# A change to a kernel

A Trainium2 kernel in raw Bass. Each change is traced through the code before it is run; then its result is given, and at the end why.

## The inputs

From the reference program:

~~~python
D_MODEL = 1024
BATCH = 1
SEQ = 512
DEPTH = 2
GRID_W = 64
CTX_LEN = 256
HEAD_DIM = 64
GROUP_W = D_MODEL // 4
N_HEADS = GROUP_W // HEAD_DIM
N_KV_HEADS = N_HEADS // 2
GQ = N_HEADS // N_KV_HEADS
KV_W = N_KV_HEADS * HEAD_DIM
IN_W = 5 * GROUP_W + 2 * (GROUP_W + 2 * KV_W)
SHORT_CONV = 3
CONF_CONV = 31
WINDOW = 128
Q_BLOCK = 128
N_EXPERTS = 16
EXPERT_FF = D_MODEL
CAPACITY_FACTOR = 2
ROPE_THETA = 10000.0
EPS = 1e-6
DEPTH_2 = 1
GDN_HEADS = 4
GDN_HEAD_DIM = 128
GDN_WIDTH = GDN_HEADS * GDN_HEAD_DIM
CONV_WIDTH = 4
CHUNK = 64
SWA_HEADS = 8
SWA_HEAD_DIM = 64
SWA_WIDTH = SWA_HEADS * SWA_HEAD_DIM
DILATED_CONFIGS = ((128, 1), (512, 4), (2048, 16))
BAND_BLOCK = 128
MIX_WIDTH = GDN_WIDTH + SWA_WIDTH
IN_SIZES = (3 * GDN_WIDTH, GDN_WIDTH, GDN_HEADS, GDN_HEADS, SWA_WIDTH, SWA_WIDTH, SWA_WIDTH)
IN_COLS = sum(IN_SIZES)
IN_SPLITS = tuple(int(c) for c in np.cumsum(IN_SIZES)[:-1])
D_FF = 2816
FFN_CONV_WIDTH = 3
RMS_EPS = 1e-6
L2_EPS = 1e-6
def setup_inputs(seed=0):
    out = dict(first_inputs(seed))
    for name, value in second_inputs(seed + 1).items():
        if name != "x":
            out[name + "_2"] = value
    return out
def setup_inputs(seed=0):
    import zlib
    import numpy as np
    out = dict(_drawn_inputs(seed))
    spreads = {}
    factors = {'ada_b': 2.932,
     'norm1_g': 6.313,
     'norm2_g': 6.537,
     'conv_b_b': 64.0,
     'conv_ln_g': 200.0,
     'conv_ln_b': 200.0,
     'sink': 8.0,
     'q_norm_g': 57.565,
     'k_norm_g': 179.969,
     'final_g': 4.461,
     'ln1_2': 3.564,
     'gdn_norm_2': 6.349,
     'ln2_2': 11.122,
     'ln_f_2': 21.485}
    for name, (base, spread) in spreads.items():
        noise = np.random.default_rng([zlib.crc32(name.encode()), seed]).standard_normal(out[name].shape)
        drawn = base * np.exp(spread * noise) if base else spread * noise
        out[name] = __import__('jax').numpy.asarray(drawn.astype(out[name].dtype))
    for name, factor in factors.items():
        out[name] = (out[name] * factor).astype(out[name].dtype)
    return out
~~~

## The kernel

This version passes the check below. Parts that the changes do not touch are left out, as marked.

~~~python
import numpy as np
import concourse.bass as bass
from concourse import mybir
from contextlib import ExitStack
F32 = mybir.dt.float32
F32R = mybir.dt.float32r
U32 = mybir.dt.uint32
ALU = mybir.AluOpType
ACT = mybir.ActivationFunctionType
AX = mybir.AxisListType
D = 1024
# ... lines 12 to 18 stand in the diff
V_C, V_CC = 0, 8
V_L = 16
V_ADA, V_N1, V_N2, V_CA, V_CB, V_CBB, V_LG, V_LB, V_LN = 0, 48, 56, 64, 70, 132, 134, 136, 138
V_LN1, V_LN2, V_CQ, V_FC = V_L + 2 * V_LN, V_L + 2 * V_LN + 8, V_L + 2 * V_LN + 16, V_L + 2 * V_LN + 64
NVEC = V_FC + 66
R_GDN, R_SINK, R_QK = 0, 128, 136
NROW = R_QK + 768
C_ID, C_ONE, C_MP, C_MN, C_IOTA, C_ROPE, C_LEV, C_CAU = 0, 128, 256, 384, 512, 576, 1088, 1984
C_TOK = 2112
BG_W = 36
NCONST = C_TOK + 6
# ... lines 30 to 50 left out
class Ring:
    def __init__(self, slots, freed):
        self.slots, self.freed, self.i = slots, freed, -1
    def take(self, *free):
        self.i += 1
        k, before = self.slots[self.i % len(self.slots)], {}
# ... lines 57 to 60 left out
        return k, [(done.sem, n) for done, n in before.items()]
def shaped(mem, off, dims):
    n = int(np.prod(dims))
    assert off + n <= mem.shape[1], (off, n)
    v = mem[:, off:off + n]
    if len(dims) == 1:
        return v
# ... lines 68 to 77 stand in the diff
        for k0, nj, c0, cw in halves:
            ld = dict(name=name, lead=lead, row=row + 128 * k0, col=col + c0, nj=nj, cw=cw, at=laid.get(name, 0),
# ... lines 80 to 93 stand in the diff
        for u in units:
            add("ada_w", (l,), 0, 8, u * 512, 512, "raw")
    ada(0, range(4))
    for l in range(2):
        first, start = len(loads), len(steps)
        for c0, cw in ((768, 512), (0, 512), (512, 256)):
            add("w_in", (l,), 0, 8, c0, cw, "f")
        for c0 in (1280, 1792):
# ... lines 102 to 107 left out
        for half in (0, 512):
            add("w_out", (l,), 0, 8, half, 512, "k")
        for e in range(17):
# ... lines 111 to 117 left out
            if e == 0:
                wide = len(loads) - (4 if l else 5)
# ... lines 120 to 122 left out
        for ld in loads[wide:]:
            ld["slots"] = (7, 8, 9, 4, 5, 6, 10, 0, 1, 2, 3) if l else (4, 5, 6, 8, 3, 12, 13, 9, 11, 1, 2, 0)
        for ld in loads[wide - (4 if l else 3):]:
            ld["expert"] = True
        if l == 0:
            last = len(loads)
# ... lines 129 to 131 left out
    for c0 in (0, 512, 1024):
        add("w_in2", (), 0, 8, c0, 512, "f")
    add("w_bg2", (), 0, 8, 0, BG_W, "f")
    for c0 in (2056, 2568):
        add("w_in2", (), 0, 8, c0, 512, "f")
    add("w_in2", (), 0, 8, 3080, 512, "k")
    add("w_in2", (), 0, 8, 1536, 512, "k")
    third, mix = len(loads), len(steps)
# ... lines 140 to 161 stand in the diff
        layer = ld["lead"][0] if "expert" in ld else layer
        if k >= NRING and (k, layer) not in fresh and not k in (4, 5, 6, 10):
            fresh.add((k, layer))
            ld["fresh"] = layer
        last[k] = ld
        for st in ld["steps"]:
# ... lines 168 to 177 stand in the diff
    ahead, done = [], 0
    for used in range(len(steps)):
        now = []
# ... lines 181 to 187 stand in the diff
                break
# ... lines 189 to 195 stand in the diff
    return (max(0, t - 1), min(4, t + 2)) if m == 0 else (0, 4)
def groups(m, t, h):
    b0, b1 = span(m, t)
    return (2 * (b1 - b0 + 2) + 3) // 4
def attention_plan(l, need_ctx):
    T = 6
    items = [(m, t, h) for m in range(2) for t in range(T if need_ctx else 4) for h in (0, 2, 1, 3)]
    parts = [0, 1] if need_ctx else [0]
    units = [(0, u) for u in range(4, 12)] + [(1, u) for u in EARLY] if need_ctx else []
    plan, keys, now = [], [], [0]
# ... lines 206 to 253 left out
    pairs = len(items) // 2
# ... lines 255 to 309 left out
    for _ in later:
# ... lines 311 to 313 left out
    parts = (0, 1) if need_ctx else (0,)
# ... lines 315 to 317 left out
def experts_plan(need_ctx):
    T = 6 if need_ctx else 4
    plan, late, work = [], [], []
    picked, routed, sent, done, given, spreads = set(), set(), [], {}, set(), set()
# ... lines 322 to 372 left out
        for half in range(2):
# ... lines 374 to 387 left out
        for _ in range((2, 0)[q] if need_ctx else (0, 2)[q]):
# ... lines 389 to 433 left out
    plan = []
# ... lines 435 to 488 left out
def program(nc, vecs, rows, frow, heads, consts, hconst, bias, x, ctxt, ada_w, w_in, w_out, router,
            w_gate, w_up, w_down, w_in2, w_bg2, w_out2, w_gate2, w_up2, w_down2, out):
    with ExitStack() as es:
# ... lines 492 to 495 left out
        VEC = sb("VEC", 128, NVEC)
        ROW = sb("ROW", 128, NROW)
        CON = sb("CON", 128, NCONST)
        RT_W = sb("ROUTER", 128, 2, 8, 32)
        X = sb("X", 128, 6, D)
        RING = sb("RING", 128, NRING, 2048)
        with nc.sbuf_tensor("WHL", [128, 2, NQ, 1024], F32R) as WHL:
            WH, WL = WHL[:, 0, :, :], WHL[:, 1, :, :]
        WIDE = sb("WIDE", 128, 3, 2048)
# ... lines 505 to 514 left out
        with nc.sbuf_tensor("AS", [128, 15360], F32R) as AS:
            pass
        AR = sb("AR", 128, 15360)
        with nc.sbuf_tensor("RR", [128, 12288], F32R) as RR:
            pass
        RF = sb("RF", 128, 12288)
        VECY, TM0, TM1 = sb("VECY", 128, 1024)[:, :], sb("TM0", 128, 512)[:, :], sb("TM1", 128, 512)[:, :]
# ... lines 522 to 531 left out
        weights_in = [sem(f"weights_in{i}") for i in range(NRING + 11)]
        P, A, V, G = Done(pe), Done(act), Done(dve), Done(pool)
        N_CONSTS = 16 * 3
        def ar(off, *dims):
            return shaped(AR, off, dims)
        def rf(off, *dims):
            return shaped(RF, off, dims)
        def asp(off, *dims):
# ... lines 540 to 546 stand in the diff
            n = ld["nj"] * ld["cw"]
            return weights_at[ld["name"]][ld["at"]:ld["at"] + 128 * n].rearrange("(p n) -> p n", n=n)
        def landing(ld):
            if ld["slot"] < NRING:
                b = RING[:, ld["slot"], :]
            elif ld["slot"] == NRING:
                b = X[:, 4:6, :].rearrange("p a b -> p (a b)")
            elif ld["slot"] < NRING + 4:
                b = WIDE[:, ld["slot"] - NRING - 1, :]
            else:
                b = (rf(8192, 2048), rf(10240, 2048), ar(4096, 2048), rf(6144, 2048), ar(2048, 2048),
                     *(X[:, t:t + 2, :].rearrange("p a b -> p (a b)") for t in (0, 2)))[ld["slot"] - NRING - 4]
            return b[:, 0:ld["nj"] * ld["cw"]]
        def load_buffer(ld):
# ... lines 561 to 568 stand in the diff
            return PS[:, 512 * k[0]:512 * k[-1] + 512]
        def score(l, i, wl):
# ... lines 571 to 582 left out
        AB, CH, UB, SG = ar(6144, 2, 768), ar(7680, 2, 768), ar(9216, 2, 768), ar(10752, 2, 768)
# ... lines 584 to 634 left out
        HTH2, HTL2 = rr(0, 8, 512), rr(4096, 8, 512)
# ... lines 636 to 645 left out
        WF, XS = WIDE[:, :, :].rearrange("p a b -> p (a b)"), X[:, 4:6, :].rearrange("p a b -> p (a b)")
# ... lines 647 to 656 left out
        RW, NWT = ar(8192, 4, 4, 128), ar(6144, 4, 512)
        ST, VNS, OS = AT[:, 0, :], [AT[:, 1, :], AT[:, 2, :]], [AT[:, 3, :], CMS[0]]
        YAT = rf(2048, 4, 512)
        YH2 = [asp(512 * j, 512) for j in range(4)] + [rr(8192 + 512 * j, 512) for j in range(4)]
# ... lines 661 to 675 stand in the diff
                            ).then_inc(tokens_in[t // 2], 16)
            e.dma_start(X[:, 4:6, :], ctxt.rearrange("(t p) d -> p t d", p=128)).then_inc(tokens_in[2], 16)
            for ld in loads:
                if "consts" in ld:
                    e.dma_start(CON[:, C_MP:NCONST], consts[:, C_MP:NCONST]).then_inc(consts_in, 16)
                    e.dma_start(ROW[:, :], rows.to_broadcast([128, NROW])).then_inc(consts_in, 16)
# ... lines 682 to 699 left out
                if ld["after"] is not None:
                    e.wait_ge(pe, P["w", ld["after"]])
                if ld["before"] is not None:
                    for st in ld["before"]["steps"]:
                        if st["raw"]:
                            e.wait_ge(pe, P["w", st["i"]])
                        elif st["pool"]:
# ... lines 707 to 712 stand in the diff
                        e.wait_ge(sums_out, 16 * 6)
                    elif layer == 0 and ld["slot"] in (9, 11):
# ... lines 715 to 718 left out
                    elif ld["slot"] != NRING:
                        e.wait_ge(pe, P["pv", 1, 31])
                e.dma_start(landing(ld), in_dram(ld)).then_inc(weights_in[ld["slot"]], 16)
            for t in range(4):
                e.wait_ge(dve, V["out", t])
                e.dma_start(out[128 * t:128 * t + 128, :], HN3[:, t, :]).then_inc(stored, 16)
            e.wait_ge(stored, 64)
        def tensor(e):
            todo, freed = iter(steps), {}
            every = Ring([(i,) for i in range(8)], freed)
            def bank(ring, key, *free):
                k, before = ring.take(*free)
                for s, n in before:
                    e.wait_ge(s, n)
                where[key] = k
                return held(*key)
            def weights():
                st = next(todo)
                if st["raw"]:
                    ld = loads[st["load"]]
                    e.wait_ge(weights_in[ld["slot"]], 16 * ld["n"])
                    return st, load_buffer(ld), None
                if st["pool"]:
                    e.wait_ge(pool, G["lo", st["i"]])
                else:
                    e.wait_ge(dve, V["lo", st["i"]])
                return (st, *halves(st))
# ... lines 746 to 750 left out
            def ada(ring, l, u, q):
# ... lines 752 to 759 left out
                st, w, _ = weights()
# ... lines 761 to 763 left out
            def turn_tiles(hn, key, name, free, features=range(8), tiles=range(4)):
                if tiles[0] == 0:
                    for j in features:
                        bank(every, name(j), free(j))
                for t in tiles:
                    e.wait_ge(dve, V["hn", key, t])
                    for j in features:
                        ins = e.transpose(held(*name(j))[:, 128 * t:128 * t + 128], hn[:, t, 128 * j:128 * j + 128], IDN)
                        if t == 3:
                            ins.then_inc(pe, P(name(j)))
# ... lines 774 to 780 left out
            def project(l, need_ctx):
                parts = [(0, 0, 512)] + ([(1, 512, 256)] if need_ctx else [])
# ... lines 783 to 949 left out
            def route(l, need_ctx):
                T = 6 if need_ctx else 4
# ... lines 952 to 992 left out
                def tokens(a, xs, st, w, begin, end):
                    for i in range(4):
                        j, r = st["k0"] + i, 64 * (i % 2)
                        ins = e.matmul(a[r:r + 64, :], xs[:, j, 0:64], w[:, i, :], start=begin and i < 2, stop=end and i > 1)
                    return ins
# ... lines 998 to 1097 left out
            def columns(names, fresh=None, ring=every):
                for c, name in enumerate(names):
                    st, h, lo = weights()
                    o = bank(ring, name[1], (name[0], name[1]))
                    for j in range(8):
                        if c == 0 and fresh is not None:
                            e.wait_ge(dve, V[fresh, j])
                        e.matmul(o, h[:, j, :], HTH2[:, j, :], start=j == 0, stop=False)
                        e.matmul(o, h[:, j, :], HTL2[:, j, :], start=False, stop=False)
                        ins = e.matmul(o, lo[:, j, :], HTH2[:, j, :], start=False, stop=j == 7)
                    ins.then_inc(pe, P(("w", st["i"]), name[1]))
            def tokens(ring, name, on, k, n, hi, lo_, nt=4, steps=1, only=None, held_steps=None):
                held_steps = held_steps or [weights() for _ in range(steps)]
                for t in range(nt) if only is None else (only,):
                    if n == 0:
                        bank(ring, (*name, t), (on, (*name, t)))
                    o, z = held(*name, t), slice(128 * t, 128 * t + 128)
                    for m, (st, h, lo) in enumerate(held_steps):
                        for i in range(2):
                            j = n + 2 * m + i
                            e.matmul(o, hi(j)[:, z], h[:, i, :], start=j == 0, stop=False)
                            e.matmul(o, hi(j)[:, z], lo[:, i, :], start=False, stop=False)
                            ins = e.matmul(o, lo_(j)[:, z], h[:, i, :], start=False, stop=j == k - 1)
                        names = [(*name, t)] if n + 2 * m == k - 2 else []
                        if t == nt - 1:
                            ins.then_inc(pe, P(("w", st["i"]), *names))
                        elif names:
                            ins.then_inc(pe, P(*names))
# ... lines 1126 to 1314 left out
            st, h, lo = weights()
            o = bank(every, ("bg",), (A, ("beta",)), (V, ("graw",)))
            for j in range(8):
                for n, (w, x_) in enumerate(((h, HTH2), (h, HTL2), (lo, HTH2))):
# ... lines 1319 to 1322 left out
            for half in range(2):
                for n in range(4 * (1 - half), 8 - 4 * half, 2):
# ... lines 1325 to 1344 stand in the diff
                for st in next(todo):
                    if st["raw"]:
# ... lines 1347 to 1361 stand in the diff
                elif q == 2:
# ... lines 1363 to 1365 left out
                    e.activation(ROW4, held("ada", l, u), ACT.Copy).then_inc(act, A(("adarow", l, u)))
            def preload(fn, c):
                e.activation(SM[0:1, c:c + 1], CON[0:1, C_ONE:C_ONE + 1], fn)
            def square(dst, key, t, src, c):
                e.activation(dst, src[:, t, :], ACT.Square, accum_out=SM[:, c + t:c + t + 1]).then_inc(act, A(("ss", key, t)))
            def root(key, t, c):
                e.wait_ge(dve, V["ms", key, t])
                e.activation(SM[:, c + t:c + t + 1], SM[:, c + t:c + t + 1], ACT.Sqrt).then_inc(act, A(("rms", key, t)))
            def normalise(dst, key, ready, first=0):
                for t, (sm, n) in enumerate(ready, first):
                    e.wait_ge(sm, n)
                    square(dst[:, t, :], key, t, X, 0)
                    if t > first:
                        root(key, t - 1, 6)
                root(key, first + len(ready) - 1, 6)
# ... lines 1381 to 1395 left out
            def project(l, need_ctx):
                parts = [(0, 0, 512)] + ([(1, 512, 256)] if need_ctx else [])
# ... lines 1398 to 1548 left out
            def route(l, need_ctx):
                T = 6 if need_ctx else 4
# ... lines 1551 to 1648 left out
            def tokens(k):
                for n in range(0, k, 2):
                    weights()
            def columns(names, fin):
                for name in names:
                    weights()
                    fin(name)
# ... lines 1656 to 1802 left out
            for l in range(2):
                need_ctx = l == 0
                T = 6 if need_ctx else 4
# ... lines 1806 to 1854 left out
            e.activation(AZ, AZ, ACT.Exp, scale=-1.0).then_inc(act, A(("gexp",)))
# ... lines 1856 to 1859 left out
            tokens(8)
            tokens(6)
            preload(ACT.Sqrt, 504)
            normalise(HN3, "2c", [(dve, V["mix2", 1, t]) for t in range(4)])
# ... lines 1864 to 1900 stand in the diff
                    weights()
# ... lines 1902 to 1918 left out
            def mean_square(key, t, c=0):
                e.wait_ge(act, A["ss", key, t])
                e.tensor_scalar(SM[:, 6 + t:7 + t], SM[:, t:t + 1], 1.0 / D, EPS, ALU.mult, ALU.add).then_inc(dve, V(("ms", key, t)))
            def scaled(dst, key, t, gain=None):
                rs = SM[:, 6 + t:7 + t]
                e.wait_ge(act, A["rms", key, t])
# ... lines 1925 to 1939 left out
            def normalise(dst, key, n):
                for t in range(n):
                    mean_square(key, t)
                    if t:
                        scaled(dst, key, t - 1)
                scaled(dst, key, n - 1)
# ... lines 1946 to 1951 left out
            def project(l, need_ctx):
                parts = [(0, 0, 512)] + ([(1, 512, 256)] if need_ctx else [])
# ... lines 1954 to 1956 left out
                def convolve_some():
                    for s, tap in pieces[:each]:
                        t0, n = ((0, 512), (512, 256))[s]
# ... lines 1960 to 1967 left out
                        else:
                            j, i = tap
                            d, w = j - 15, vb + V_CB + 2 * j + i
                            lo, hi = max(0, -d), min(n, n - d)
# ... lines 1972 to 2208 left out
            def route(l, need_ctx):
                T = 6 if need_ctx else 4
# ... lines 2211 to 2220 left out
                    e.tensor_copy(PARTS[:, 512:768], held("parts", l, 1)[:, 0:256]).then_inc(dve, V(("parts", l, 1)))
# ... lines 2222 to 2254 left out
                e.tensor_tensor(PO[both, :], PO[both, :], MK[both, :], ALU.mult).then_inc(dve, V(("places", l)))
# ... lines 2256 to 2379 left out
            def tokens(name, k, residual=False, key=None, gain=None, later=0):
                for n in range(0, k - 2 * later, 2):
                    weights()
                if residual:
                    for t in range(4):
                        z = slice(512 * name[-1], 512 * name[-1] + 512)
                        e.wait_ge(pe, P[(*name, t)])
                        e.tensor_tensor(X[:, t, z], held(*name, t), X[:, t, z], ALU.add).then_inc(dve, V((*name, t)))
                        if key and name[-1]:
                            if gain is not None and t == 2:
                                e.wait_ge(rows_in, 32)
                            behind(HN3, key, t, 3, gain)
                for _ in range(later):
                    weights()
# ... lines 2394 to 2484 left out
                        e.tensor_tensor(AT[:, h, :], held("kk", h), WS[h], ALU.mult).then_inc(dve, V(("kkd", h)))
# ... lines 2486 to 2564 left out
            for l in range(2):
                need_ctx = l == 0
                T = 6 if need_ctx else 4
# ... lines 2568 to 2633 left out
            e.tensor_tensor_scan(GR, RESET, GR, 0.0, ALU.mult, ALU.add).then_inc(dve, V(("g",)))
            between()
# ... lines 2636 to 2673 stand in the diff
                rt, src = RTD[t], QKV[:, t, 512 + 64 * h0:512 + 384]
                sv = src.rearrange("p (h d) -> p h d", d=64)
# ... lines 2676 to 2679 left out
                e.tensor_tensor(sv, sv, SSD[:, t, h0:6].unsqueeze(2).to_broadcast([128, 6 - h0, 64]), ALU.mult
                                ).then_inc(pool, G())
                e.wait_ge(pool, G.n)
                e.tensor_tensor(src, src, ROW[:, R_QK + 384 * l + 64 * h0:R_QK + 384 * l + 384], ALU.mult
                                ).then_inc(pool, G())
                e.wait_ge(pool, G.n)
                if t < 4:
                    co = C_ROPE + 128 * t
                    cos = CON[:, co:co + 64].unsqueeze(1).to_broadcast([128, 6, 64])
                    e.tensor_tensor(T1.rearrange("p (h d) -> p h d", d=64), sv, cos, ALU.mult).then_inc(pool, G())
# ... lines 2690 to 2692 left out
                    for b_ in range(2):
                        for a_ in range(2):
                            sn = n5[:, a_, b_, :].unsqueeze(1).to_broadcast([128, 6, 16])
                            e.tensor_tensor(o5[:, :, a_, b_, :], s5[:, :, a_, 1 - b_, :], sn, ALU.mult).then_inc(pool, G())
                e.wait_ge(pool, G.n)
# ... lines 2698 to 2711 left out
            for l in range(2):
                need_ctx = l == 0
                nt = 6 if need_ctx else 4
# ... lines 2715 to 2765 left out
            for what, *k in plan2:
                if what in ("col", "tok", "early"):
                    weights()
                elif what == "values":
# ... lines 2770 to 2772 left out
                    e.tensor_tensor(VTOK[:, t, :, :], VTOK[:, t, :, :], by_token(BC, t), ALU.mult).then_inc(pool, G())
                elif what == "keys":
                    t, = k
                    e.wait_ge(act, A["tok", t, 4])
                    e.tensor_tensor(RW[:, t, :, :], KTOK[:, t, :, :], by_token(BC, t), ALU.mult).then_inc(pool, G())
                    e.wait_ge(pool, G.n)
                    e.wait_ge(act, A["eg",])
                    e.tensor_tensor(RW[:, t, :, :], RW[:, t, :, :], by_token(EG, t), ALU.mult).then_inc(pool, G(("rw", t)))
                elif what == "kdec":
                    t, = k
                    e.wait_ge(act, A["kdc",])
                    e.tensor_tensor(KTOK[:, t, :, :], KTOK[:, t, :, :], by_token(KDC, t), ALU.mult).then_inc(pool, G(("kdec", t)))
                elif what == "causal":
# ... lines 2786 to 2788 left out
                    e.tensor_tensor(d3, d3, cau, ALU.mult).then_inc(pool, G(("causal", h)))
                elif what == "mask":
                    n, h = k
                    mk = CON[:, C_LEV + 128 * n:C_LEV + 128 * n + 128].unsqueeze(1).to_broadcast([128, 4, 128])
                    if n == 1:
                        e.wait_ge(dve, V["qdec", h])
                    else:
                        e.wait_ge(pe, P["cm", n - 1, h])
# ... lines 2797 to 2803 stand in the diff
            done.again()
        block = es.enter_context(nc.Block())
        @block.sync
        def _(e):
            sync(e)
        @block.tensor
        def _(e):
            tensor(e)
        @block.scalar
        def _(e):
            scalar(e)
        @block.vector
        def _(e):
            vector(e)
        @block.gpsimd
        def _(e):
# ... lines 2820 to 2861 left out
def as_loaded(weights):
    loads, size = weight_steps()[0], {}
    for ld in loads:
        size[ld["name"]] = ld["at"] + 128 * ld["nj"] * ld["cw"]
    out = {name: np.empty(size[name], np.float32) for name in weights}
    for ld in loads:
        nj, cw, name = ld["nj"], ld["cw"], ld["name"]
# ... lines 2869 to 2917 left out
~~~

## The check

Each version is built for the chip and then run in the instruction-level simulator with its race detector on. The run must end, and the outputs must be finite and agree with the reference within bounds. A version can fail by a data race, a semaphore race, a deadlock, NaN or inf, wrong values, a read of memory that it has not written, or a refusal by the build. The simulator fills memory that was never written with NaN and refuses most reads of bytes that still belong to an earlier tile.

## Change 1, to the kernel above

~~~diff
--- before.py
+++ after.py
@@ -12,7 +12,8 @@
 NRING = 3
 NQ = 3
 LOOK = 2
-FFN = ((0, 1536), (1536, 2816))
+FFN = ((0, 8), (8, 16), (16, 22))
+SEVEN = (1, 2, 6, 5, 7, 3, 4)
 COLUMNS = (6, 7, 8, 9, 0, 1, 2, 3, 4, 5)
 NEG = -1.0e30
 EPS = 1e-6
@@ -68,10 +69,27 @@
     names = "abcd"[:len(dims)]
     return v.rearrange(f"p ({' '.join(names)}) -> p {' '.join(names)}", **dict(zip(names[1:], dims[1:])))
 EARLY, LATE = (0, 1, 2, 3, 7, 8, 9, 10, 11), (4, 5, 6)
+def ffn_plan():
+    plan = []
+    for part, (t0, t1) in enumerate(FFN):
+        for u in range(t0 // 2, t1 // 2):
+            plan += [("w",), ("gate", 2 * u), ("sum", u, 1), ("sum", u, 2), ("conv", 2 * u)]
+            if u == 0:
+                plan += [("other",), ("operand", 6), ("operand", 5)]
+            plan += [("silu", 2 * u), ("w",), ("gate", 2 * u + 1), ("sum", u, 3), ("sum", u, 4), ("conv", 2 * u + 1)]
+            if u == 0:
+                plan += [("operand", 7), ("operand", 4)]
+            for p in SEVEN:
+                plan += [("w",), ("product", u, p)]
+                plan += {1: [("E", u)], 2: [("silu", 2 * u + 1)], 6: [("U2", u), ("C11", u)], 7: [("UB", u), ("C22", u)],
+                         4: [("UC", u), ("gu", u)]}.get(p, [])
+            plan += [("gh", u), ("gl", u)]
+        plan += [("down", part, 0), ("down", part, 1)]
+    return plan
 def weight_steps():
     loads, steps, laid = [], [], {}
     def add(name, lead, row, nk, col, w, mode):
-        if mode == "f":
+        if mode in "fu":
             halves = [(0, 8, c, min(256, w - c)) for c in range(0, w, 256)]
         else:
             halves = [(k, min(4, nk - k), 0, w) for k in range(0, nk, 4)]
@@ -80,14 +98,20 @@
                       steps=[], slots=(0, 1, 2))
             laid[name] = ld["at"] + 128 * nj * cw
             loads.append(ld)
-            if mode == "raw":
+            sums = {}
+            if mode == "u":
+                k_, c_ = {1: 0, 2: 4, 4: 4}, {1: 0, 2: 0, 4: 128}
+                sums = dict(enumerate({1: 0, 2: 0, 4: 0, 5: 1, 6: 2, 7: 3, 3: 4}[p] for p in SEVEN))
+                parts = [((slice(k_.get(p, 0), k_.get(p, 0) + 4), slice(c_.get(p, 0), c_.get(p, 0) + 128)), 0, 4, 0) for p in SEVEN]
+            elif mode == "raw":
                 parts = [(None, k0, nj, 0)]
             elif mode == "f":
                 parts = [((slice(0, 8), slice(c, min(c + 128, cw))), 0, 8, c0 + c) for c in range(0, cw, 128)]
             else:
                 parts = [((slice(j, j + 2), slice(0, cw)), k0 + j, 2, 0) for j in range(0, nj, 2)]
-            for part, kk, n, cc in parts:
-                st = dict(i=len(steps), load=len(loads) - 1, raw=mode == "raw", part=part, k0=kk, n=n, c0=cc)
+            for m, (part, kk, n, cc) in enumerate(parts):
+                st = dict(i=len(steps), load=len(loads) - 1, raw=mode == "raw", part=part, k0=kk, n=n, c0=cc, sum=sums.get(m, 0),
+                          single=mode == "u", low=mode == "u" and m in (1, 6) or mode == "f" and cc % 256 == 128)
                 ld["steps"].append(st)
                 steps.append(st)
     def ada(l, units):
@@ -140,22 +164,24 @@
     for half in (0, 512):
         for k0 in (512, 0) if half == 0 else (0, 512):
             add("w_out2", (), k0, 4, half, 512, "k")
-    for r0, r1 in FFN:
-        for c0 in range(r0, r1, 512):
-            for wt in ("w_gate2", "w_up2"):
-                add(wt, (), 0, 8, c0, min(512, r1 - c0), "f")
+    last_block, ffn = len(loads), len(steps)
+    for t0, t1 in FFN:
+        for u in range(t0 // 2, t1 // 2):
+            add("w_gate2", (), 0, 8, 256 * u, 256, "f")
+            add("w_up2", (), 0, 8, 256 * u, 256, "u")
+            loads[-1]["unit"] = u
         for half in (0, 512):
-            add("w_down2", (), r0, (r1 - r0) // 128, half, 512, "k")
-    for ld in loads[third:]:
-        ld["slots"] = (0, 1, 2, 3)
+            add("w_down2", (), 128 * t0, t1 - t0, half, 512, "k")
+    for n, ld in enumerate(loads[third:]):
+        ld["slots"] = (0, 1, 2, 3) if n < last_block - third else (0, 1, 2)
     for st in steps[mix:mix + LOOK + 1]:
         st["behind"] = True
     turn, slots, last, count = -1, (), {}, {}
-    q, last_q, nq, wide, split = -1, {}, 0, None, None
+    q, last_q, nq, wide, split = 0, {}, 0, None, None
     layer, fresh = None, set()
     for ld in loads:
         new = ld["slots"] != slots and slots[:3] != ld["slots"][:3]
-        turn, slots = (0 if new or ld is loads[third] else turn + 1), ld["slots"]
+        turn, slots = (0 if new or ld is loads[third] or ld is loads[last_block] else turn + 1), ld["slots"]
         k = slots[turn % len(slots)]
         count[k] = count.get(k, 0) + 1
         ld.update(slot=k, n=count[k], before=last.get(k), after=split if k in (4, 5, 6, 10) else None)
@@ -168,10 +194,12 @@
             if st["raw"]:
                 wide = st["i"] if k in (4, 5, 6) or "expert" in ld and layer == 0 else wide
                 continue
-            q = (q + 1) % NQ
-            st.update(q=q, after=wide, before=last_q.get(q), pool=nq % 2 == 1)
-            split, last_q[q] = st["i"], st
-            nq += 1
+            q = (q if st["single"] else q + q % 2) % (2 * NQ)
+            mine = (q,) if st["single"] else (q, q + 1)
+            st.update(q=q, after=wide, before=max((last_q[h] for h in mine if h in last_q), key=lambda b: b["i"], default=None),
+                      pool=st["low"] if "unit" in ld or ld["name"] == "w_gate2" else nq % 2 == 1)
+            last_q.update({h: st for h in mine})
+            split, q, nq = st["i"], q + len(mine), nq + 1
     next(ld for ld in loads if ld["slot"] == NRING)["rows"] = True
     next(ld for ld in loads if ld["slot"] == NRING and ld["lead"][0])["sums"] = True
     next(ld for ld in loads[third:] if ld["slot"] == NRING)["scratch"] = True
@@ -181,7 +209,7 @@
         if used in (start, mix):
             ahead.append(steps[used:used + LOOK + 1])
             done = used + LOOK + 1
-        while done < len(steps) and done <= used + LOOK:
+        while done < len(steps) and (done <= used + LOOK if done < ffn else steps[done]["before"]["i"] < used):
             if used < mix <= done:
                 break
             if not steps[done]["raw"] and steps[done]["after"] is not None and used <= steps[done]["after"]:
@@ -189,7 +217,8 @@
             now.append(steps[done])
             done += 1
         ahead.append(now)
-    return loads, steps, ahead
+    n = len(ahead) - (len(steps) - ffn)
+    return loads, steps, ahead, ahead[:n] + [[]] + ahead[n:-1]
 def span(m, t):
     if t >= 4:
         return 0, 0
@@ -540,7 +569,7 @@
             return shaped(AS, off, dims)
         def rr(off, *dims):
             return shaped(RR, off, dims)
-        loads, steps, ahead = weight_steps()
+        loads, steps, ahead, low_ahead = weight_steps()
         weights_at = dict(ada_w=ada_w, w_in=w_in, w_out=w_out, w_gate=w_gate, w_up=w_up, w_down=w_down, w_in2=w_in2, w_bg2=w_bg2,
                           w_out2=w_out2, w_gate2=w_gate2, w_up2=w_up2, w_down2=w_down2)
         def in_dram(ld):
@@ -561,8 +590,12 @@
             return landing(ld).rearrange("p (j n) -> p j n", j=ld["nj"])
         def halves(st):
             nj, cw = st["n"], st["part"][1].stop - st["part"][1].start
-            h, lo = WH[:, st["q"], 0:nj * cw], WL[:, st["q"], 0:nj * cw]
+            z = slice(512 * st["q"], 512 * st["q"] + nj * cw)
+            h, lo = (w[:, :, :].rearrange("p a b -> p (a b)")[:, z] for w in (WH, WL))
             return h.rearrange("p (j n) -> p j n", j=nj), lo.rearrange("p (j n) -> p j n", j=nj)
+        def unsplit(st):
+            js, cs = st["part"]
+            return SUMS[st["sum"] - 1] if st["sum"] else load_buffer(loads[st["load"]])[:, js, cs]
         where = {}
         def held(*key):
             k = where.get(key, (0,))
@@ -661,15 +694,21 @@
         YL2 = [asp(4096 + 512 * j, 512) for j in range(4)] + [rr(10240 + 512 * j, 512) for j in range(4)]
         plan2 = second_plan()
         HN3 = ar(11264, 4, 1024)
-        GH, GL = asp(0, 12, 512), asp(6144, 12, 512)
-        GS = [ar(12288 + 512 * i, 512) for i in range(6)]
+        GH, GL = asp(0, 8, 512), asp(4096, 8, 512)
+        GS = [ar(8192 + 1024 * i, 1024) for i in range(3)]
+        XF = ar(0, 8, 512)
+        R11, R12, R21, R22 = (XF[:, 4 * k:4 * k + 4, 256 * t:256 * t + 256] for k in range(2) for t in range(2))
+        TQ = {p: ar(4096 + 1024 * n, 4, 256) for n, p in enumerate((5, 6, 7, 4))}
+        OTHER = {5: (RR, 8192), 6: (RR, 10240), 7: (AS, 11264), 4: (AS, 13312)}
+        OPERAND = {p: tuple(shaped(t, o + 1024 * n, (4, 256)) for n in range(2)) for p, (t, o) in OTHER.items()}
+        OPERAND.update({p: tuple(t[:, 4 * k:4 * k + 4, 256 * h:256 * h + 256] for t in (HTH2, HTL2))
+                        for p, k, h in ((1, 0, 0), (2, 1, 0), (3, 1, 1))})
+        SUMS = [shaped(XS, 512 * i, (4, 128)) for i in range(4)]
+        E1, Q = TM0[:, 0:256], CON[:, C_MP:C_MP + 1792]
+        Q_U2, Q_U4, Q_UB = Q[:, 1024:1280], Q[:, 1280:1536], Q[:, 1280:1792]
+        plan3 = ffn_plan()
         heads2 = [(h, qt) for h in range(8) for qt in range(4)]
         tiles4 = [slice(128 * t, 128 * t + 128) for t in range(4)]
-        def ffn_plan():
-            for part, (r0, r1) in enumerate(FFN):
-                for c0 in range(r0, r1, 512):
-                    nt = min(4, (r1 - c0) // 128)
-                    yield part, r0, [(c0 // 128 + c, (c0 - r0) // 128 + c) for c in range(nt)]
         def sync(e):
             for t in (0, 2):
                 e.dma_start(X[:, t:t + 2, :], x[128 * t:128 * t + 256, :].rearrange("(t p) d -> p t d", p=128)
@@ -707,6 +746,8 @@
                             e.wait_ge(pool, G["lo", st["i"]])
                         else:
                             e.wait_ge(dve, V["lo", st["i"]])
+                    if "unit" in ld["before"]:
+                        e.wait_ge(pool, G["sum", ld["before"]["unit"], 4])
                 if "fresh" in ld:
                     layer = ld["fresh"]
                     if layer == 0 and ld["slot"] in (3, 12, 13):
@@ -1325,20 +1366,38 @@
                     turn = 4 * (1 - half)
                     tokens(every, ("mix2", half), V, 8, n, lambda j: YH2[(j + turn) % 8], lambda j: YL2[(j + turn) % 8])
             tokens(every, ("mix2", 1), V, 8, 4, lambda j: YH2[j], lambda j: YL2[j], 4, 2)
-            turn_tiles(HN3, "2c", lambda j: ("x3T", j), lambda j: (V, ("x3T", j)))
-            for part, r0, pairs in ffn_plan():
-                columns([(V, ("gate", f)) for f, _ in pairs], "x3T")
-                columns([(V, ("gu", f)) for f, _ in pairs])
-                if pairs[-1][0] == FFN[part][1] // 128 - 1:
-                    nf = (FFN[part][1] - r0) // 128
-                    for half in range(2):
-                        last = 4 * (part == half == 1)
-                        for n in range(0, nf - last, 2):
-                            if half == 0:
-                                e.wait_ge(dve, V["gl", r0 // 128 + n + 1])
-                            tokens(every, ("down2", part, half), V, nf, n, lambda j: GH[:, j, :], lambda j: GL[:, j, :])
-                        if last:
-                            tokens(every, ("down2", part, half), V, nf, nf - 4, lambda j: GH[:, j, :], lambda j: GL[:, j, :], 4, 2)
+            turn_tiles(HN3, "2c", lambda j: ("x3T", j), lambda j: (A, ("xf", j)) if j > 1 else (V, ("x3T", j)))
+            places = {1: ("p1", 0), 2: ("pa", 0), 6: ("pa", 256), 5: ("pb", 0), 7: ("pb", 256), 3: ("pc", 0), 4: ("pc", 256)}
+            frees = {1: (A, "E"), 2: (V, "C11"), 5: (V, "C22"), 3: (V, "UC")}
+            for what, *k in plan3:
+                if what == "gate":
+                    columns([(V, ("gate", k[0]))], "x3T" if k[0] == 0 else None)
+                elif what == "product":
+                    u, p = k
+                    st, h, lo = weights()
+                    name, c0 = places[p]
+                    if p in frees:
+                        on, done = frees[p]
+                        bank(every, (name, u), (on, (done, u)))
+                    o = held(name, u)[:, c0:c0 + 256]
+                    if u == 0 and p > 3:
+                        e.wait_ge(dve, V["operand", p])
+                    xh, xl = OPERAND[p]
+                    for j in range(4):
+                        e.matmul(o, h[:, j, :], xh[:, j, :], start=j == 0, stop=False)
+                        e.matmul(o, h[:, j, :], xl[:, j, :], start=False, stop=False)
+                        ins = e.matmul(o, lo[:, j, :], xh[:, j, :], start=False, stop=j == 3)
+                    ins.then_inc(pe, P(("w", st["i"]), ("product", u, p)))
+                elif what == "down":
+                    part, half = k
+                    t0, t1 = FFN[part]
+                    last = 4 * (half and part + 1 == len(FFN))
+                    for n in range(0, t1 - t0 - last, 2):
+                        if half == 0:
+                            e.wait_ge(dve, V["gl", (t0 + n) // 2])
+                        tokens(every, ("down2", part, half), V, t1 - t0, n, lambda j: GH[:, j, :], lambda j: GL[:, j, :])
+                    if last:
+                        tokens(every, ("down2", part, half), V, t1 - t0, t1 - t0 - 4, lambda j: GH[:, j, :], lambda j: GL[:, j, :], 4, 2)
         def scalar(e):
             todo = iter(ahead)
             def weights():
@@ -1347,15 +1406,17 @@
                         continue
                     ld = loads[st["load"]]
                     h, _ = halves(st)
-                    js, cs = st["part"]
                     if st["before"] is not None:
                         e.wait_ge(pe, P["w", st["before"]["i"]])
                     if st["after"] is not None:
                         e.wait_ge(pe, P["w", st["after"]])
                     if "behind" in st:
                         e.wait_ge(dve, V["y2", 7])
-                    e.wait_ge(weights_in[ld["slot"]], 16 * ld["n"])
-                    e.activation(h, load_buffer(ld)[:, js, cs], ACT.Copy).then_inc(act, A(("hi", st["i"])))
+                    if st["sum"]:
+                        e.wait_ge(pool, G["sum", ld["unit"], st["sum"]])
+                    else:
+                        e.wait_ge(weights_in[ld["slot"]], 16 * ld["n"])
+                    e.activation(h, unsplit(st), ACT.Copy).then_inc(act, A(("hi", st["i"])))
             def ada(l, u, q):
                 if q < 2:
                     weights()
@@ -1864,37 +1925,52 @@
             tokens(2)
             e.dma_start(VECY, frow[1:2, :].to_broadcast([128, D])).then_inc(rows_in, 16)
             split2(HTH2, "x3T", V_LN2)
+            for j in range(2, 8):
+                e.wait_ge(dve, V["x3T", j])
+                e.activation(XF[:, j, :], held("x3T", j), ACT.Copy, scale=VEC[:, V_LN2 + j:V_LN2 + j + 1]).then_inc(act, A(("xf", j)))
             preload(ACT.Silu, 504)
-            slot = 0
-            for part, r0, pairs in ffn_plan():
-                for n, (f, _) in enumerate(pairs):
+            for what, *k in plan3:
+                if what == "w":
                     weights()
-                    g_ = GS[(slot + n) % 6]
+                elif what == "down":
+                    tokens(FFN[k[0]][1] - FFN[k[0]][0])
+                elif what == "operand":
+                    p, = k
+                    if p in (5, 6):
+                        e.wait_ge(pool, G["other", p])
+                    else:
+                        e.wait_ge(dve, V["other", p])
+                    e.activation(OPERAND[p][0], TQ[p], ACT.Copy).then_inc(act, A(("operand", p)))
+                elif what == "E":
+                    u, = k
+                    e.wait_ge(pe, P["product", u, 1])
+                    if u:
+                        e.wait_ge(dve, V["C11", u - 1])
+                    e.activation(E1, held("p1", u)[:, 0:256], ACT.Copy).then_inc(act, A(("E", u)))
+                elif what == "silu":
+                    f, = k
+                    g_ = GS[f // 2 % 3][:, 512 * (f % 2):512 * (f % 2) + 512]
                     e.wait_ge(dve, V["gate", f])
                     e.activation(g_, g_, ACT.Silu).then_inc(act, A(("gsilu", f)))
-                for n, (f, fl) in enumerate(pairs):
-                    weights()
-                    e.wait_ge(dve, V["gu", f])
-                    if part and f == FFN[1][0] // 128:
-                        e.wait_ge(pe, P["down2", 0, 1, 3])
-                    e.activation(GH[:, fl, :], GS[(slot + n) % 6], ACT.Copy).then_inc(act, A(("gh", f)))
-                slot += len(pairs)
-                if pairs[-1][0] == FFN[part][1] // 128 - 1:
-                    nf = (FFN[part][1] - r0) // 128
-                    for half in range(2):
-                        tokens(nf)
+                elif what == "gh":
+                    u, = k
+                    part = next(n for n, (t0, t1) in enumerate(FFN) if 2 * u < t1)
+                    fl = 2 * u - FFN[part][0]
+                    e.wait_ge(dve, V["gu", u])
+                    if part and fl == 0:
+                        e.wait_ge(pe, P["down2", part - 1, 1, 3])
+                    e.activation(GH[:, fl:fl + 2, :], GS[u % 3].rearrange("p (a b) -> p a b", a=2), ACT.Copy).then_inc(act, A(("gh", u)))
             preload(ACT.Sqrt, 504)
-            normalise(HN3, "2d", [(dve, V["down2", 1, 1, t]) for t in range(4)])
+            normalise(HN3, "2d", [(dve, V["down2", 2, 1, t]) for t in range(4)])
         def vector(e):
-            todo = iter(ahead)
+            todo = iter(low_ahead)
             def weights():
                 for st in next(todo):
                     if st["raw"] or st["pool"]:
                         continue
                     h, lo = halves(st)
-                    js, cs = st["part"]
                     e.wait_ge(act, A["hi", st["i"]])
-                    e.tensor_tensor(lo, load_buffer(loads[st["load"]])[:, js, cs], h.bitcast(F32), ALU.subtract
+                    e.tensor_tensor(lo, unsplit(st), h.bitcast(F32), ALU.subtract
                                     ).then_inc(dve, V(("lo", st["i"])))
             def ada(l, u, q):
                 if q < 2:
@@ -2636,38 +2712,74 @@
             for half in range(2):
                 tokens(("mix2", half), 8, True, "2c", None, half)
             split2(HTH2, HTL2, "x3T", V_LN2)
-            slot = 0
-            for part, r0, pairs in ffn_plan():
-                for n, (f, _) in enumerate(pairs):
+            for what, *k in plan3:
+                if what == "w":
                     weights()
-                    g_ = GS[(slot + n) % 6]
+                elif what == "down":
+                    part, half = k
+                    tokens(("down2", part, half), FFN[part][1] - FFN[part][0], True, "2d" if part + 1 == len(FFN) else None, VECY)
+                elif what == "conv":
+                    f, = k
+                    g_ = GS[f // 2 % 3][:, 512 * (f % 2):512 * (f % 2) + 512]
                     e.wait_ge(pe, P["gate", f])
-                    e.wait_ge(dve, V.n)
                     convolve(g_, ("gate", f), 3, lambda j: VEC[:, V_FC + 22 * j + f:V_FC + 22 * j + f + 1])
-                for n, (f, fl) in enumerate(pairs):
-                    weights()
-                    g_ = GS[(slot + n) % 6]
-                    e.wait_ge(pe, P["gu", f])
-                    e.wait_ge(act, A["gsilu", f])
-                    e.tensor_tensor(g_, held("gu", f), g_, ALU.mult).then_inc(dve, V(("gu", f)))
-                    e.wait_ge(act, A["gh", f])
-                    e.tensor_tensor(GL[:, fl, :], g_, GH[:, fl, :].bitcast(F32), ALU.subtract).then_inc(dve, V(("gl", f)))
-                slot += len(pairs)
-                if pairs[-1][0] == FFN[part][1] // 128 - 1:
-                    nf = (FFN[part][1] - r0) // 128
-                    for half in range(2):
-                        tokens(("down2", part, half), nf, True, "2d" if part else None, VECY)
+                elif what == "other":
+                    e.wait_ge(act, A["xf", 7])
+                    e.tensor_tensor(TQ[7], R22, R12, ALU.subtract).then_inc(dve, V(("other", 7)))
+                    e.wait_ge(pool, G["other", 6])
+                    e.tensor_tensor(TQ[4], R21, TQ[6], ALU.subtract).then_inc(dve, V(("other", 4)))
+                elif what == "operand":
+                    p, = k
+                    e.wait_ge(act, A["operand", p])
+                    e.tensor_tensor(OPERAND[p][1], TQ[p], OPERAND[p][0].bitcast(F32), ALU.subtract).then_inc(dve, V(("operand", p)))
+                elif what == "C11":
+                    u, = k
+                    e.wait_ge(pe, P["product", u, 6])
+                    e.wait_ge(act, A["E", u])
+                    if u:
+                        e.wait_ge(dve, V["gu", u - 1])
+                    e.tensor_tensor(Q[:, 0:256], held("pa", u)[:, 0:256], E1, ALU.add).then_inc(dve, V(("C11", u)))
+                elif what == "U2":
+                    u, = k
+                    e.wait_ge(pe, P["product", u, 6])
+                    e.wait_ge(act, A["E", u])
+                    e.tensor_tensor(Q_U2, held("pa", u)[:, 256:512], E1, ALU.add).then_inc(dve, V(("U2", u)))
+                elif what == "UB":
+                    u, = k
+                    e.wait_ge(pe, P["product", u, 7])
+                    e.wait_ge(dve, V["U2", u])
+                    e.tensor_tensor(Q_UB.rearrange("p (a b) -> p a b", a=2), held("pb", u).rearrange("p (a b) -> p a b", a=2),
+                                    Q_U2.unsqueeze(1).to_broadcast([128, 2, 256]), ALU.add).then_inc(dve, V(("UB", u)))
+                elif what == "C22":
+                    u, = k
+                    e.wait_ge(dve, V["UB", u])
+                    e.tensor_tensor(Q[:, 768:1024], held("pb", u)[:, 256:512], Q_U4, ALU.add).then_inc(dve, V(("C22", u)))
+                elif what == "UC":
+                    u, = k
+                    e.wait_ge(pe, P["product", u, 4])
+                    e.tensor_tensor(Q[:, 256:768], held("pc", u), Q_UB, ALU.add).then_inc(dve, V(("UC", u)))
+                elif what == "gu":
+                    u, = k
+                    e.wait_ge(act, A["gsilu", 2 * u + 1])
+                    e.wait_ge(dve, V["UC", u])
+                    e.tensor_tensor(GS[u % 3], Q[:, 0:1024], GS[u % 3], ALU.mult).then_inc(dve, V(("gu", u)))
+                elif what == "gl":
+                    u, = k
+                    part = next(n for n, (t0, t1) in enumerate(FFN) if 2 * u < t1)
+                    fl = 2 * u - FFN[part][0]
+                    e.wait_ge(act, A["gh", u])
+                    e.tensor_tensor(GL[:, fl:fl + 2, :], GS[u % 3].rearrange("p (a b) -> p a b", a=2), GH[:, fl:fl + 2, :].bitcast(F32),
+                                    ALU.subtract).then_inc(dve, V(("gl", u)))
         def gpsimd(e):
-            todo = iter(ahead)
+            todo = iter(low_ahead)
             def weights(n=1):
                 for _ in range(n):
                     for st in next(todo):
                         if st["raw"] or not st["pool"]:
                             continue
                         h, lo = halves(st)
-                        js, cs = st["part"]
                         e.wait_ge(act, A["hi", st["i"]])
-                        e.tensor_tensor(lo, load_buffer(loads[st["load"]])[:, js, cs], h.bitcast(F32), ALU.subtract
+                        e.tensor_tensor(lo, unsplit(st), h.bitcast(F32), ALU.subtract
                                         ).then_inc(pool, G(("lo", st["i"])))
             def turn(l, t, need_ctx):
                 h0 = 0 if (t < 4 or need_ctx) else 4
@@ -2797,7 +2909,42 @@
                     e.tensor_tensor(CMS[h].rearrange("p (t i) -> p t i", i=128),
                                     AT[:, h, :].rearrange("p (t i) -> p t i", i=128), mk, ALU.mult
                                     ).then_inc(pool, G(("cm", n, h)))
-            weights(8 + 44 + 2 * 6 + 2 * 5)
+            weights(8)
+            of_unit = {ld["unit"]: ld for ld in loads if "unit" in ld}
+            def low_done(st):
+                if st["pool"]:
+                    e.wait_ge(pool, G["lo", st["i"]])
+                else:
+                    e.wait_ge(dve, V["lo", st["i"]])
+            for st in [ld for ld in loads if ld["slot"] == NRING][-1]["steps"]:
+                low_done(st)
+            for j in range(2):
+                e.wait_ge(dve, V["x3T", j])
+                e.tensor_tensor(XF[:, j, :], HTH2[:, j, :].bitcast(F32), HTL2[:, j, :].bitcast(F32), ALU.add).then_inc(pool, G(("xf", j)))
+            e.wait_ge(act, A["xf", 3])
+            e.wait_ge(pool, G["xf", 1])
+            e.tensor_tensor(TQ[5], R12, R11, ALU.subtract).then_inc(pool, G(("other", 5)))
+            e.wait_ge(act, A["xf", 7])
+            e.wait_ge(pool, G["other", 5])
+            e.tensor_tensor(TQ[6], R22, TQ[5], ALU.subtract).then_inc(pool, G(("other", 6)))
+            for what, *k in plan3:
+                if what == "w":
+                    weights()
+                elif what == "down":
+                    weights((FFN[k[0]][1] - FFN[k[0]][0]) // 2)
+                elif what == "sum":
+                    u, i = k
+                    ld = of_unit[u]
+                    b = load_buffer(ld)
+                    l11, l21, l12, l22 = (b[:, 4 * k_:4 * k_ + 4, 128 * f:128 * f + 128] for k_ in range(2) for f in range(2))
+                    o, a, c, op = ((SUMS[0], l21, l22, ALU.add), (SUMS[1], SUMS[0], l11, ALU.subtract),
+                                   (SUMS[2], l11, l21, ALU.subtract), (SUMS[3], l12, SUMS[1], ALU.subtract))[i - 1]
+                    e.wait_ge(weights_in[ld["slot"]], 16 * ld["n"])
+                    if u:
+                        low_done(next(st for st in of_unit[u - 1]["steps"] if st["sum"] == i))
+                    if i in (2, 4):
+                        e.wait_ge(pool, G["sum", u, i // 2])
+                    e.tensor_tensor(o, a, c, op).then_inc(pool, G(("sum", u, i)))
         for engine in (sync, tensor, scalar, vector, gpsimd):
             engine(Counting())
         for done in (P, A, V, G):
~~~

### Trace

1. Hunks in order.
- `FFN` becomes tile ranges (0,8), (8,16), (16,22), and `SEVEN` gives the product order.
- `ffn_plan` becomes a global plan. `weight_steps` gets mode "u": seven single steps per `w_up2` load.
- The last block uses ring slots 0,1,2. WH/WL become six half slots.
- The lookahead changes, and `low_ahead` is one call later for the lo makers.
- `halves` and `unsplit` are changed or new. GH, GL, GS, XF, TQ, OPERAND, SUMS, E1 and Q are placed.
- `sync` gains a wait on `("sum", unit, 4)`.
- `tensor` gets products in banks p1, pa, pb, pc. `scalar`, `vector` and `gpsimd` get matching actions.

2. Is the algebra right? The blocks of b in generator order are l11=(k0,f0), l21=(k0,f1), l12=(k1,f0), l22=(k1,f1).
- The sums are S1=l21+l22, S2=S1-l11, S3=l11-l21, S4=l12-S2.
- The operands are T1=R12-R11, T2=R22-T1, T3=R22-R12, and TQ[4]=R21-T2.
- Steps 5,6,7,3 map to sums 1,2,3,4; steps 1,2,4 slice (k0,f0), (k1,f0), (k1,f1). Operands 1,2,3 are R11, R21, R22.
- Results: C11=P2+P1 and U2=P6+P1. UB=[U2+P5, U2+P7]. C22=P7+U4. UC=[P3+U4, P4+U3], where the sign of P4 is already flipped by TQ[4].
- Q holds C11,C12,C21,C22, which is two feature tiles by 512 tokens, as GS holds them. The product is exact.

3. Half slots, first unit, with B the first gate step and q even, say 0. The two gate steps take 0-1 and 2-3; the seven singles take 4,5,0,1,2,3,4. Then q=5 rounds to 0. `before` for the next gate step is B+5, for the next first single B+8, which is three steps back. Down steps take pairs, so `before` is at least three back. A part of eight down steps shifts q by 16 mod 6 = 4, and the pattern rotates unchanged.

4. Can the one-call shift of `low_ahead` starve the PE? Step U with `before` U-3 enters `ahead` at U-2 and the lo list at U-1. The PE needs it at U. At the boundary, steps B and B+1 are still in the unshifted part, and B+2 enters `ahead[B]`, read by the lo makers at call B+1. The dropped `ahead[-1]` is empty, since the last step was taken earlier. In the last down half, two weights are taken together; step U+1 has `before` U-2, so its lo is made at call U. This holds.

5. Can the sums deadlock with the hi copies? P6 and P5 (B+4, B+5) have `before` B, so their hi copies fall in scalar call B+1. They wait for sums 2 and 1, which Pool issues between calls B and B+1. P7 and P3 fall in call B+2; Pool has issued sums 3 and 4 before it. Pool's wait for the previous unit's lo concerns calls already behind it. No cycle is found.

6. Is SUMS space free? It is X[:,4:6,:], slot 3. Loads from `last_block` use slots 0,1,2, and Pool waits `low_done` for every step of the last slot-3 load. Later overwrites wait for the lo of the same sum in the previous unit. SUMS[1], read by sum 4, is rewritten only after `G["sum", u, 1]`, a later count on the same Pool semaphore. The DMA reuse of the `w_up2` buffer waits for its lo steps and for sum 4, after sum 3.

7. AS and AR share memory, so XF (0-4096) lies under GH and TQ (4096-8192) under GL. The first `gh` waits `V["gu",0]`, behind the vector's `other` and `operand` entries, and `other` 4 waited for Pool's `other` 6. Every XF and TQ reader is done. OPERAND 7 and 4 fill 11264-15360, HN3's place; their source needs `xf` 7, which needs the transposes. The final normalise writes HN3 only after `V["down2",2,1,t]`, later than all products. OPERAND 5 and 6 take RR 8192-12288, holding YH2 and YL2 that mix2 has read.

8. XF for j below 2 is built on Pool from HTH2+HTL2 in SBUF, so Pool touches no PSUM, which the Trainium skill's PSUM page forbids. For j above 1, ScalarE reads PSUM after `V["x3T",j]`, and the bank is freed by `("xf",j)`.

9. PSUM sharing: P2 and P6 share bank pa, P5 and P7 pb, P3 and P4 pc. The Trainium skill's PSUM page says a starting matmul clears only the written bits of its bank, not data. P2 has stopped before P6 starts, so its values stay. Could a reader meet a PE write in that bank? U2 and C11 wait product 6, UB waits product 7, UC waits product 4; E1 is copied from p1 alone. Frees name the last readers: C11 after U2, C22 after UB. No such overlap occurs.

10. Vector scratch: E1 is rewritten after `V["C11",u-1]`, which follows U2. Q[0:256] waits `gu` u-1. Q_U2's old reader UB(u-1) was waited at C22(u-1); Q_UB's old reader UC at `gu`. Q covers CON columns 256-2048, masks and rope of finished work; identity and ones lie below 256. Hidden earlier readers of CON and TM0 cannot be checked, but the printed mask readers precede the Pool sums in count order.

11. The removed `e.wait_ge(dve, V.n)` before `convolve`: GS[u%3] was last read by `gl(u-3)`, followed by own-semaphore waits at C22 and `gu` in units u-2 and u-1. For u=0,1,2 the region held finished work. The inside of `convolve` is left out.

12. Down sections: the first part waits `gl` 0 to 3 with n = 0,2,4,6. The last has six tiles, three steps per half; Pool takes 3, scalar 3, vector 3. GH reuse at fl=0 waits the prior part's last down matmul. Eight banks serve two halves, each freed by the residual add.

13. The riskiest new access is the write of Q and E1 over shared scratch whose old readers are partly unseen; the `product` waits, behind Pool's and the PE's earlier work, order it. No printed line fails, so the forecast is a pass, with residual risk in left-out readers and in `convolve`.

Verdict before the run: it passes the check (chance of passing: 79 in 100).

### Result

The version failed with a data race.

~~~text
RaceCondition: Single-core race (core 0)
READ(AR) without proper synchronization with prior op WRITE(AR) which is Pool instruction #251, but this READ is only synchronized with Pool instructions through #249.
Prior Instruction I-24740 :  PL TensorTensor wait:S[dve_done]>=2321 out=[dt.float32@AR_set:[[15360, 128], [1, 512]]] in=[dt.float32@RR_set:[[12288, 128], [1, 512]], dt.float32@RR_set+4096:[[12288, 128], [1, 512]]] op=AluOpType.add  update:S[pool_done]++1
Current Instruction I-23596 : DVE TensorTensor wait:S[act_done]>=1574 out=[dt.float32@AR_set+6144:[[15360, 128], [1, 1024]]] in=[dt.float32@AR_set+2304:[[15360, 128], [512, 4], [1, 256]], dt.float32@AR_set+256:[[15360, 128], [512, 4], [1, 256]]] op=AluOpType.subtract  update:S[dve_done]++1
~~~

## Trying a fix

The current instruction is the vector engine's subtraction at AR+6144, `TQ[7]`, from AR+2304 (`R22`) and AR+256 (`R12`). The prior one, Pool instruction #251, adds RR+0 and RR+4096 into AR+0: it is `("xf", 0)`. `R12` spans `XF` rows 0 to 3. ScalarE writes rows 2 to 7, but Pool writes rows 0 and 1. Before this subtraction the added branch `what == "other"` waits only for `A["xf", 7]`, and ScalarE's loop never waits for Pool's adds, so DVE knows Pool only through #249. For this read, step 7 saw only the `xf` 7 wait. The repair must order both Pool rows before this read; `G["xf", 1]` counts both. The wait belongs at the reader, since ScalarE does not need those rows. Pool's `other` 5 has this wait already, and `other` 4 follows `G["other", 6]`; the slip stands nowhere else in print.

~~~diff
--- before.py
+++ after.py
@@ -2726,4 +2726,5 @@
                 elif what == "other":
                     e.wait_ge(act, A["xf", 7])
+                    e.wait_ge(pool, G["xf", 1])
                     e.tensor_tensor(TQ[7], R22, R12, ALU.subtract).then_inc(dve, V(("other", 7)))
                     e.wait_ge(pool, G["other", 6])
~~~

The new wait covers the Pool writes of `XF` rows 0 and 1, and `A["xf", 7]` covers the rest. Pool's two adds need only `V["x3T", 0]`, `V["x3T", 1]` and low halves of steps before the last block, all issued earlier by DVE, so no cycle arises. No space or count changes. The first race may have hidden another: the left-out `convolve`, whose preceding wait was removed, and the old users of TM0 and CON remain the main risk. Chance of passing: 77 in 100.

The patched version passed the check.

The pass confirms that the wait on `G["xf", 1]` closes the race, and no hidden second fault appeared; the patched version was not run on a chip. It cures the fault and gives up no part of the change; the added wait asks only for the two Pool adds whose rows `TQ[7]` reads. The forecast's "all issued earlier by DVE" is false: `low_done` waits on Pool's count where `st["pool"]` holds. No other printed place needs mending.

## Why change 1 failed

The deciding rule is that a cross-engine read needs a wait covering every engine that wrote its bytes; a count from one writer says nothing of the other unless that writer was already ordered after the other's writes, by its own wait or through another engine, before that count. The Trainium skill's overview calls unsynchronised concurrent access to one memory a real hazard, so a chip could compute `TQ[7]` from stale data (not run). Before the change neither `XF` nor `TQ` existed, so there was no such read to protect.

The trace in hindsight. No step asked who writes each row that `TQ[7]` reads. Step 8 noted that rows below 2 are built on Pool and rows above 1 on ScalarE, but tested only PSUM access and bank release. Step 7 looked at the "other" branch and said "`other` 4 waited for Pool's `other` 6", using it for a later overwrite. It did not notice that this wait stands after the subtract into `TQ[7]`.

Pool's own code gave the contrast: before `TQ[5]` it waits on both `A["xf", 3]` and `G["xf", 1]`.

Step 13 then ranked the scratch writes to Q and E1 as the riskiest access, although this read had not been tested. Its statement "No printed line fails" was false. Step 10's closing claim, that old mask readers "precede the Pool sums in count order", quoted no wait, though the patched version keeps those lines and passes. The half-slot counts of step 3 and the sum mapping of step 2 recount correctly.

To carry over. When a change fills one buffer from two engines, expand every slice that reads it into rows and require, before that read, a wait (or an explicit drain or barrier) covering each writing engine, a wait being either on its own count or on a later count of an engine that was already ordered after it. A wait placed after the read in the same branch does not count.
